# Two-layer transformer block with forgetting attention, retention and memory attention

A Trainium2 kernel in raw Bass, and a series of changes to it. Each change is traced through the code, then its result is given.

Every engine runs its own loop over `DEPTH` = 2 layers. The sync queue loads weight chunks into `stage`; the scalar engine takes row sums of squares, the high fp16 parts, SiLU and exponentials, and the vector engine takes the low parts, rotary embedding, scaling and gating. GPSIMD turns sums of squares into inverse RMS values and reduces maxima across partitions. The tensor engine runs projection units in the two banks of `pj` and transposes in the two banks of `tr`. Semaphores hold running counts: a consumer waits for a value such as `l * N_TR + u + 1`, and the release counts `pj_free`, `tr_free` and `s_free` are seeded with `CR` = 2 so that two slots start free.

## The inputs

The reference program's inputs, by name, type and shape:

~~~text
x: float32 [1, 1024, 1024]
mem: float32 [1, 256, 1024]
w_in: float32 [2, 1024, 3592]
b_f: float32 [2, 8]
w_out: float32 [2, 1024, 1024]
w_mem_kv: float32 [2, 1024, 512]
pre_norm: float32 [2, 1024]
post_norm: float32 [2, 1024]
mem_norm: float32 [2, 1024]
~~~

## The kernel

This version passes the check below. Parts that the changes do not touch are left out, as marked.

~~~python
from contextlib import ExitStack
import concourse.bass as bass
from concourse import mybir
F32 = mybir.dt.float32
F16 = mybir.dt.float16
BF16 = mybir.dt.bfloat16
I32 = mybir.dt.int32
ALU = mybir.AluOpType
ACT = mybir.ActivationFunctionType
AX = mybir.AxisListType
RMAX = bass.bass_isa.ReduceOp.max
P = 128
D = 1024
S = 1024
DEPTH = 2
HD = 64
N_MEM = 256
FOX, RET, MEM = 8, 4, 4
EPS = 1e-6
ND = D // P
NT = S // P
NMT = N_MEM // P
HALF = S // 512
FOX_W, RET_W, MEM_W = FOX * HD, RET * HD, MEM * HD
C_FF = 4 * FOX_W
C_RQ = C_FF + FOX
C_RK = C_RQ + RET_W
C_RZ = C_RK + 2 * RET_W
C_MQ = C_RZ + RET_W
C_MZ = C_MQ + MEM_W
MKV, FFRQ, RKRV, RZ, MQ, MZ, FQ, FK, FV, FZ, WO0, WO1 = range(12)
G_PRE, G_MEM, G_ONE = range(3)
CHUNKS = [(2 * MEM_W, 0, G_MEM), (FOX + RET_W, C_FF, G_PRE), (2 * RET_W, C_RK, G_PRE), (RET_W, C_RZ, G_PRE),
          (MEM_W, C_MQ, G_PRE), (MEM_W, C_MZ, G_PRE), (FOX_W, 0, G_PRE), (FOX_W, FOX_W, G_PRE),
          (FOX_W, 2 * FOX_W, G_PRE), (FOX_W, 3 * FOX_W, G_PRE), (512, 0, G_ONE), (512, 512, G_ONE)]
NCH = len(CHUNKS)
_USES = [("mk", 2), ("mv", NMT), ("ffrq", NT), ("rkrv", NT), ("rz", NT), ("mq", 4), ("mo", MEM), ("mz", NT),
         ("fq", 8), ("fk", 8), ("fv", NT), ("fo", FOX), ("fz", NT), ("wo0", NT), ("wo1", NT)]
PJ = {}
N_PJ = 0
# ... lines 41 to 44 left out
TR_NORM = 0
TR_RET = TR_NORM + 2 * (NMT + NT)
TR_F = TR_RET + 2 * NT
TR_ATT = TR_F + 2
ITEMS = [(0, h, t, NMT) for h in range(MEM) for t in range(NT)] + \
        [(1, h, t, t + 1) for h in range(FOX) for t in range(NT)]
N_MI = MEM * NT
N_IT = len(ITEMS)
ITEM_TR = []
# ... lines 54 to 57 left out
TR_Y = _u
N_TR = TR_Y + 2 * NT
assert N_TR % 2 == 0 and N_IT % 2 == 0
CR = 2
def n_full(u):
    return u - min(max(u - PJ["mo"], 0), MEM) - min(max(u - PJ["fo"], 0), FOX)
N_FULL = n_full(N_PJ)
def n_hi(u):
    return u - min(max(u - TR_RET, 0), TR_ATT - TR_RET)
N_HI = n_hi(N_TR)
SPLIT = [PJ["mk"], PJ["mk"] + 1] + [PJ["mv"] + i for i in range(NMT)] + [PJ["mq"] + i for i in range(4)] + \
        [PJ["fq"] + i for i in range(8)] + [PJ["fk"] + i for i in range(8)] + [PJ["fv"] + i for i in range(NT)]
N_SPLIT = len(SPLIT)
NAT = [(PJ["mk"] + i, 8) for i in range(2)] + [(PJ["mq"] + i, 4) for i in range(4)] + \
      [(PJ["fq"] + i, 4) for i in range(8)] + [(PJ["fk"] + i, 8) for i in range(8)]
NAT_AT = {u: v for v, (u, _) in enumerate(NAT)}
NAT_LAYER = 16 * sum(n for v, (_, n) in enumerate(NAT) if v % 2 == 0)
assert NAT_LAYER == 16 * sum(n for v, (_, n) in enumerate(NAT) if v % 2 == 1)
def nat_count(u):
    v = NAT_AT[u]
    return 16 * sum(n for w, (_, n) in enumerate(NAT) if w <= v and w % 2 == v % 2)
N_Z = 3 * NT
N_SS = NMT + 2 * NT
def build(nc, x, mem, w_in, b_f, w_out, w_mkv, g_pre, g_post, g_mem, tables, masks, out):
    ctx = ExitStack()
    with ctx:
        def sb(name, shape, dt=F32):
            return ctx.enter_context(nc.sbuf_tensor(name, shape, dt))
        def sem(name):
            return ctx.enter_context(nc.semaphore(name))
        hT = sb("hT", [P, 2, ND, S], F16)
        stage = sb("stage", [P, ND, 512])
        wp = sb("wp", [P, 2, 2, ND, 512], F16)
        y = sb("y", [P, NT, D])
        cb = sb("cb", [P, 2, S])
        tp = sb("tp", [P, 2, S])
        pt = sb("pt", [P, 2, 2, S], F16)
        region = sb("region", [P, 16384])
        tab = sb("tab", [P, 1164])
        msk = sb("msk", [P, 2, P], BF16)
        fcol = sb("fcol", [P, NT, FOX])
        fabs = sb("fabs", [P, NT, FOX])
# ... lines 100 to 130 left out
        def words(a, n, rows=P):
            return region[0:rows, a:a + n]
# ... lines 133 to 156 left out
        pj = ctx.enter_context(nc.psum_tensor("pj", [P, 2, 512], F32))
        tr = ctx.enter_context(nc.psum_tensor("tr", [P, 2, 512], F32))
        sp = ctx.enter_context(nc.psum_tensor("sp", [P, 2, S], F32))
        ret_a, ret_o, ret_kv = sp[:, 0, 0:512], sp[:, 0, 512:1024], sp[0:HD, 1, 0:256]
        cdram = nc.dram_tensor("c_rows", (FOX, S), F32, kind="Internal").ap()
# ... lines 162 to 212 left out
        def chunk_src(l, c):
            width, c0, _ = CHUNKS[c]
            w = w_mkv if c == MKV else (w_out if c >= WO0 else w_in)
            return w.rearrange("l (p t) n -> l p t n", p=P)[l, :, :, c0:c0 + width]
        x_rows = x.rearrange("b (t p) d -> (b t) p d", p=P)
        mem_rows = mem.rearrange("b (t p) d -> (b t) p d", p=P)
        out_rows = out.rearrange("b (t p) d -> (b t) p d", p=P)
        block = ctx.enter_context(nc.Block())
        @block.sync
        def _(q):
            def load_w(l, c):
                q.wait_ge(w_ok, l * NCH + c + 1)
                q.sem_inc(held, 1)
                q.dma_start(stage[:, :, 0:CHUNKS[c][0]], chunk_src(l, c)).then_inc(w_in_sb, 16)
            def spread(l, u, dst, k_like, head0, s0, n):
                slot = NAT_AT[u] % 2
                q.wait_ge(pj_free, l * N_PJ + u + 1 + CR)
                for b in range(2):
                    rows = slice(HD * b, HD * b + HD)
                    hi, lo = pt[rows, slot, 0, 0:n], pt[rows, slot, 1, 0:n]
                    h = head0 + b
                    if k_like:
                        for a, part in ((0, hi), (1, lo)):
                            for r in range(2):
                                q.dma_start(dst[HD * r:HD * r + HD, h, a, s0:s0 + n], part).then_inc(stk_in[slot], 16)
                    else:
                        q.dma_start(dst[0:HD, h, s0:s0 + n], hi).then_inc(stk_in[slot], 16)
                        q.dma_start(dst[HD:P, h, s0:s0 + n], lo).then_inc(stk_in[slot], 16)
            q.dma_start(tab[:], tables).then_inc(tab_in, 16)
            q.dma_start(msk[:], masks).then_inc(tab_in, 16)
            q.dma_start(out_rows[0:NT // 2], x_rows[0:NT // 2]).then_inc(st_out[0], 16)
            q.dma_start(out_rows[NT // 2:NT], x_rows[NT // 2:NT]).then_inc(st_out[1], 16)
            with q.Fori(0, DEPTH) as l:
                load_w(l, MKV)
                for i in range(2):
                    q.wait_ge(st_out[i], l * 16 * (NT // 2) + 16)
                for g, src in ((G_PRE, g_pre), (G_MEM, g_mem)):
                    q.dma_start(gcol[:, g, :], src.rearrange("l (p t) -> l p t", p=P)[l]).then_inc(g_in, 16)
                q.dma_start(bfb[:], b_f[l].partition_broadcast(P)).then_inc(g_in, 16)
                load_w(l, FFRQ)
                for i in range(2):
                    spread(l, PJ["mk"] + i, mkst, True, 2 * i, 0, N_MEM)
                load_w(l, RKRV)
                load_w(l, RZ)
                load_w(l, MQ)
# ... lines 258 to 277 left out
                q.wait_ge(s_free, l * N_IT + N_IT + CR)
                q.dma_start(gpost, g_post[l].partition_broadcast(P)).then_inc(gp_in, 16)
                load_w(l, WO1)
                q.wait_ge(pj_free, l * N_PJ + PJ["wo0"] + CR)
                for s in range(2):
                    q.dma_start(tp[:, s, :], out_rows[s]).then_inc(xr_in[s], 16)
                for s in range(NT):
                    q.wait_ge(out_ok, l * NT + s + 1)
                    q.dma_start(out_rows[s], tp[:, s % 2, :]).then_inc(st_out[s % 2], 16)
                    if s + 2 < NT:
                        q.wait_ge(st_out[s % 2], l * 16 * (NT // 2) + 16 * (s // 2) + 32)
                        q.dma_start(tp[:, s % 2, :], out_rows[s + 2]).then_inc(xr_in[s % 2], 16)
            for i in range(2):
                q.wait_ge(st_out[i], 16 + DEPTH * 16 * (NT // 2))
            q.wait_ge(c_out, 16 * DEPTH)
        @block.gpsimd
        def _(pool):
            pool.memset(negh[:], -0.5)
            pool.memset(ones1[:], 1.0)
            pool.memset(gcol[:, G_ONE, :], 1.0).then_inc(consts, 1)
            def chunk_max(l, c):
                pool.wait_ge(amax_p, l * NCH + c + 1)
                pool.sem_inc(held, 1)
                pool.partition_all_reduce(amax[:], pmax[:], P, RMAX).then_inc(amax_a, 1)
            def inv_rms(l, j):
                pool.wait_ge(ss_ok, l * N_SS + j + 1)
                pool.sem_inc(held, 1)
                pool.tensor_scalar(msq[:, j:j + 1], ssq[:, j:j + 1], 1.0 / D, EPS, ALU.mult, ALU.add)
                pool.drain()
                pool.tensor_tensor(rstd[:, j:j + 1], msq[:, j:j + 1], negh[:, 0:1], ALU.pow).then_inc(rstd_ok, 1)
            pool.wait_ge(consts, 1)
            with pool.Fori(0, DEPTH) as l:
                for j in range(NMT + NT):
                    inv_rms(l, j)
                    if j == 3:
                        chunk_max(l, MKV)
                chunk_max(l, FFRQ)
                chunk_max(l, RKRV)
                chunk_max(l, RZ)
                for s in range(NT):
                    pool.wait_ge(gss_ok, l * NT + s + 1)
                    pool.sem_inc(held, 1)
                    pool.tensor_scalar(gms[:, s, :], gss[:, s, :], 1.0 / HD, EPS, ALU.mult, ALU.add)
                    pool.drain()
                    pool.tensor_tensor(gnr[:, s, :], gms[:, s, :], negh[:], ALU.pow).then_inc(gnr_ok, 1)
                for c in range(MQ, NCH):
                    chunk_max(l, c)
                for j in range(NMT + NT, N_SS):
                    inv_rms(l, j)
        @block.scalar
        def _(act):
            def prep(l, c, k):
                if not 3 <= k <= 6:
                    return
                width, slot = CHUNKS[c][0], c % 2
                if k == 3:
                    act.wait_ge(w_scale, l * NCH + c + 1)
                    if c >= 2:
                        act.wait_ge(pj_full, l * N_FULL + n_full(LAST[c - 2] + 1))
                for dt in (2 * (k - 3), 2 * (k - 3) + 1):
                    last = act.activation(wp[:, slot, 0, dt, 0:width], stage[:, dt, 0:width], ACT.Copy,
                                          scale=gs[:, slot, dt:dt + 1])
                last.then_inc(w_hi, 1)
            def split_hi(l, u, dst, n):
                act.wait_ge(pj_full, l * N_FULL + n_full(u) + 1)
                if u in NAT_AT and NAT_AT[u] >= 2:
                    prev = NAT[NAT_AT[u] - 2][0]
                    act.wait_ge(stk_in[NAT_AT[u] % 2], l * NAT_LAYER + nat_count(prev))
                act.activation(dst, pj[:, u % 2, 0:n], ACT.Copy).then_inc(pj_hi, 1)
            def tr_split_hi(l, u, dst, shape_t):
                act.wait_ge(tr_full, l * N_TR + u + 1)
                n = shape_t * P
                src = tr[:, u % 2, 0:n]
                if len(dst.shape) == 3:
                    src = src.rearrange("p (t n) -> p t n", t=shape_t)
                act.activation(dst, src, ACT.Copy).then_inc(tr_hi, 1)
            def silu(l, u, c, width):
                act.wait_ge(pj_full, l * N_FULL + n_full(u) + 1)
                act.activation(tp[:, u % 2, 0:width], pj[:, u % 2, 0:width], ACT.Silu,
                               scale=unsc[:, c:c + 1]).then_inc(silu_ok, 1)
            def attend(l, i0, n_items):
                for i in range(i0, i0 + n_items + 1):
                    if i < i0 + n_items:
                        kind, h, t, nk = ITEMS[i]
                        act.wait_ge(nm_ok, l * N_IT + i + 1)
                        act.activation(tp[:, i % 2, 0:nk * P], tp[:, i % 2, 0:nk * P], ACT.Exp,
                                       bias=nm[:, i % 4:i % 4 + 1], scale=sc2[:, kind, 0:1],
                                       accum_out=rs[:, h % 2, t:t + 1]).then_inc(p_ok, 1)
                    if i > i0:
                        j = i - 1
                        nk = ITEMS[j][3]
                        if j - 2 >= i0:
                            act.wait_ge(pv_done, l * N_IT + j - 1)
                        for b, u in enumerate(ITEM_TR[j]):
                            w = min(4, nk - 4 * b)
                            tr_split_hi(l, u, pt[:, j % 2, 0, 512 * b:512 * b + w * P], w)
            act.wait_ge(tab_in, 32)
            with act.Fori(0, DEPTH) as l:
                def load_rows(j):
                    src = mem_rows[j] if j < NMT else out_rows[j - NMT]
                    act.dma_start(tp[:, j % 2, :], src).then_inc(xt_in[j % 2], 16)
                for i in range(2):
                    act.wait_ge(st_out[i], l * 16 * (NT // 2) + 16)
                load_rows(0)
                load_rows(1)
                for j in range(NMT + NT + 1):
                    if j < NMT + NT:
                        act.wait_ge(xt_in[j % 2], l * 16 * ((NMT + NT) // 2) + 16 * (j // 2) + 16)
                        if j >= 1:
                            act.wait_ge(ss_ok, l * N_SS + j)
                        act.activation(junk, tp[:, j % 2, :], ACT.Square,
                                       accum_out=ssq[:, j:j + 1]).then_inc(ss_ok, 1)
                    if j >= 1:
                        m = j - 1
# ... lines 392 to 409 left out
                for k in range(NT):
                    prep(l, RZ, k)
                act.wait_ge(fa_ok, l + 1)
                act.activation(fabs[:], fabs[:], ACT.Exp, scale=-1.0).then_inc(fe_ok, 1)
                act.wait_ge(fe_ok, l + 1)
                act.activation(fabs[:], fabs[:], ACT.Ln, bias=1.0).then_inc(fl_ok, 1)
                for s in range(NT):
                    silu(l, PJ["rz"] + s, RZ, RET_W)
# ... lines 418 to 439 left out
                for s in range(NT + 1):
                    if s < NT:
                        silu(l, PJ["fz"] + s, FZ, FOX_W)
                        prep(l, WO0, s)
                    if s >= 1:
                        for b in range(2):
                            tr_split_hi(l, TR_Y + 2 * (s - 1) + b, hT[:, 0, 4 * b:4 * b + 4, (s - 1) * P:s * P], 4)
                for s in range(NT):
                    prep(l, WO1, s)
                for s in range(NT):
                    j = NMT + NT + s
                    act.wait_ge(o_ok, l * NT + s + 1)
                    act.wait_ge(ss_ok, l * N_SS + j)
                    act.activation(words(8192, 1024), ost[:, s, :], ACT.Square,
                                   accum_out=ssq[:, j:j + 1]).then_inc(ss_ok, 1)
        @block.tensor
        def _(pe):
            def open_unit(l, u):
                pe.wait_ge(pj_free, l * N_PJ + u + 1)
            def rows_unit(l, u, c, lhs, t, c0, n):
                open_unit(l, u)
                for dt in range(ND):
                    for a, b in ((0, 0), (0, 1), (1, 0)):
                        last = pe.matmul(pj[:, u % 2, 0:n], lhs[:, a, dt, t * P:t * P + P],
                                         wp[:, c % 2, b, dt, c0:c0 + n],
                                         start=(dt == 0 and a + b == 0), stop=(dt == ND - 1 and a == 1))
                last.then_inc(pj_full, 1)
            def cols_unit(l, u, c, rhs, e0, s0, n):
                open_unit(l, u)
                for dt in range(ND):
                    for a, b in ((0, 0), (0, 1), (1, 0)):
                        last = pe.matmul(pj[:, u % 2, 0:n], wp[:, c % 2, a, dt, e0:e0 + P],
                                         rhs[:, b, dt, s0:s0 + n],
                                         start=(dt == 0 and a + b == 0), stop=(dt == ND - 1 and a == 1))
                last.then_inc(pj_full, 1)
            def chunk_ready(l, c):
                pe.wait_ge(w_ok, l * NCH + c + 2)
            def transposes(l, u, srcs, rows=P):
                pe.wait_ge(tr_free, l * N_TR + u + 1)
                if rows != P:
                    pe.sem_inc(held, 1)
                for k, src in enumerate(srcs):
                    last = pe.transpose(tr[0:rows, u % 2, k * P:k * P + P], src, ident)
                last.then_inc(tr_full, 1)
            def ret_out(l, s):
                pe.wait_ge(ra_ok, l * NT + s + 1)
                if s > 0:
                    pe.wait_ge(state_ok, l * NT + s)
                    pe.wait_ge(ro_free, l * NT + s)
                r = s % 2
                for h in range(RET):
                    e = slice(h * HD, h * HD + HD)
                    last = pe.matmul(ret_o[:, e], aT[:, r, h * P:h * P + P], rv[:, r, e], start=True, stop=True)
                if s > 0:
                    for h in range(RET):
                        e = slice(h * HD, h * HD + HD)
                        last = pe.matmul(ret_o[:, 256 + h * HD:256 + h * HD + HD], qkT[:, r, 0, h * P:h * P + P],
                                         state[:, r, e], start=True, stop=True)
                last.then_inc(ro_full, 1)
            def ret_transposes(l, s):
                pe.wait_ge(kr_ok, l * NT + s + 1)
                transposes(l, TR_RET + 2 * s, [qr[:, s, h * HD:h * HD + HD] for h in range(RET)], HD)
                transposes(l, TR_RET + 2 * s + 1, [kr[:, s % 2, h * HD:h * HD + HD] for h in range(RET)], HD)
            def ret_scores(l, s):
                r = s % 2
# ... lines 505 to 529 left out
            def item_transposes(l, i):
                pe.wait_ge(p_ok, l * N_IT + i + 1)
                nk = ITEMS[i][3]
                for b, u in enumerate(ITEM_TR[i]):
                    transposes(l, u, [tp[:, i % 2, k * P:k * P + P] for k in range(4 * b, min(nk, 4 * b + 4))])
            def item_values(l, i):
                kind, h, t, nk = ITEMS[i]
                u = (PJ["fo"] if kind else PJ["mo"]) + h
                if t == 0:
                    open_unit(l, u)
                pe.wait_ge(tr_free, l * N_TR + ITEM_TR[i][-1] + 1 + CR)
                v = fvs if kind else mvs
                o = pj[:, u % 2, t * HD:t * HD + HD]
                e = slice(h * HD, h * HD + HD)
                for k in range(nk):
                    for a, b in ((0, 0), (0, 1), (1, 0)):
                        last = pe.matmul(o, pt[:, i % 2, a, k * P:k * P + P], v[:, b, k, e],
                                         start=(k == 0 and a + b == 0), stop=(k == nk - 1 and a == 1))
                last.then_inc(pv_done, 1)
            def attend(l, i0, n_items):
                end = i0 + n_items
                for i in range(i0, end + 3):
                    if i < end:
                        item_scores(l, i)
                    if i0 <= i - 3:
                        item_values(l, i - 3)
                    if i0 <= i - 1 < end:
                        item_transposes(l, i - 1)
            pe.wait_ge(tab_in, 32)
            with pe.Fori(0, DEPTH) as l:
                for j in range(NMT + NT):
                    pe.wait_ge(xh_ok, l * (NMT + NT) + j + 1)
                    for b in range(2):
                        transposes(l, TR_NORM + 2 * j + b,
                                   [tp[:, j % 2, k:D:ND] for k in range(4 * b, 4 * b + 4)])
                pe.wait_ge(tr_free, l * N_TR + TR_RET + CR)
                chunk_ready(l, MKV)
                for i in range(2):
                    cols_unit(l, PJ["mk"] + i, MKV, memT, i * P, 0, N_MEM)
                for i in range(NMT):
                    rows_unit(l, PJ["mv"] + i, MKV, memT, i, MEM_W, MEM_W)
                chunk_ready(l, FFRQ)
                for s in range(NT):
                    rows_unit(l, PJ["ffrq"] + s, FFRQ, hT, s, 0, FOX + RET_W)
                chunk_ready(l, RKRV)
                for s in range(NT + 2):
                    if s < NT:
                        rows_unit(l, PJ["rkrv"] + s, RKRV, hT, s, 0, 2 * RET_W)
                    if s >= 2:
                        ret_out(l, s - 2)
# ... lines 580 to 626 left out
        def _(dve):
# ... lines 628 to 657 left out
            def power_of_two(up, down, m):
                dve.tensor_scalar(down.bitcast(I32), m.bitcast(I32), 0x7F800000, None, ALU.bitwise_and)
                dve.drain()
                dve.tensor_scalar(up.bitcast(I32), down.bitcast(I32), -1.0, float(0x7F000000), ALU.mult, ALU.add)
                dve.drain()
            def split_lo(l, u, hi, lo, n):
                dve.wait_ge(pj_hi, l * N_SPLIT + SPLIT.index(u) + 1)
                dve.tensor_tensor(lo, pj[:, u % 2, 0:n], hi, ALU.subtract).then_inc(pj_free, 1)
            def tr_split_lo(l, u, hi, lo, w):
                dve.wait_ge(tr_hi, l * N_HI + n_hi(u) + 1)
                src = tr[:, u % 2, 0:w * P]
                if len(hi.shape) == 3:
                    src = src.rearrange("p (t n) -> p t n", t=w)
                dve.tensor_tensor(lo, src, hi, ALU.subtract).then_inc(tr_free, 1)
            def gate(l, u, z, s, c0, width):
                dve.wait_ge(silu_ok, l * N_Z + z + 1)
                yv = y[:, s, c0:c0 + width]
                dve.tensor_tensor(yv, yv, tp[:, u % 2, 0:width], ALU.mult).then_inc(pj_free, 1)
            def rotary(src, dst, scale):
                s8 = src.rearrange("p (h j) -> p h j", j=32)
                dve.scalar_tensor_tensor(rot[:, 0, :].rearrange("p (h j) -> p h j", j=32), s8, scale, cos_now,
                                         ALU.mult, ALU.mult)
                last = dve.scalar_tensor_tensor(rot[:, 1, :].rearrange("p (h j) -> p h j", j=32), s8, scale, sin_now,
                                                ALU.mult, ALU.mult)
                return last
            def rotary_sum(dst):
                t1 = rot[:, 0, :].rearrange("p (h two j) -> p h two j", two=2, j=32)
                t2 = rot[:, 1, :].rearrange("p (h two j) -> p h two j", two=2, j=32)
                d = dst.rearrange("p (h two j) -> p h two j", two=2, j=32)
                dve.tensor_tensor(d[:, :, 0, :], t1[:, :, 0, :], t2[:, :, 1, :], ALU.subtract)
                return dve.tensor_tensor(d[:, :, 1, :], t1[:, :, 1, :], t2[:, :, 0, :], ALU.add)
            def heads(ap):
                return ap.rearrange("p (h e) -> p h e", h=RET)
            def over_head(col, n=P):
                return col.unsqueeze(2).to_broadcast([n, RET, HD])
            def item_max(l, i, i0):
# ... lines 694 to 707 left out
            def head_out(l, i):
# ... lines 709 to 718 left out
                dve.tensor_tensor(y[:, :, c0:c0 + HD], pj[:, u % 2, :].rearrange("p (t e) -> p t e", t=NT),
                                  rec[:, r, :].unsqueeze(2).to_broadcast([P, NT, HD]), ALU.mult).then_inc(pj_free, 1)
            def attend(l, i0, n_items):
                end = i0 + n_items
# ... lines 723 to 735 left out
            def attention_scale(kind, cq, ck):
                dve.tensor_scalar(sc2[:, kind, 0:1], unsc[:, cq:cq + 1], unsc[:, ck:ck + 1], HD ** -0.5,
                                  ALU.mult, ALU.mult)
                dve.tensor_scalar(sc2[:, kind, 2:3], sval[:, cq:cq + 1], sval[:, ck:ck + 1], -(HD ** 0.5),
                                  ALU.mult, ALU.mult)
                dve.drain()
                dve.tensor_scalar(sc2[:, kind, 1:2], sc2[:, kind, 0:1], -1.0, None, ALU.mult)
                dve.drain()
            dve.wait_ge(consts, 1)
            dve.sem_inc(pj_free, CR)
            dve.sem_inc(tr_free, CR)
            dve.sem_inc(s_free, CR)
            dve.sem_inc(w_ok, 1)
            dve.wait_ge(tab_in, 32)
            with dve.Fori(0, DEPTH) as l:
                dve.wait_ge(g_in, l * 48 + 48)
                dve.scalar_tensor_tensor(gabs[:], gcol[:], -1.0, gcol[:], ALU.mult, ALU.max).then_inc(gabs_ok, 1)
                for j in range(NMT + NT + 1):
                    if j < NMT + NT:
                        dve.wait_ge(rstd_ok, l * N_SS + j + 1)
                        dve.tensor_scalar(tp[:, j % 2, :], tp[:, j % 2, :], rstd[:, j:j + 1], None,
                                          ALU.mult).then_inc(xh_ok, 1)
                    if j >= 1:
                        m = j - 1
                        for b in range(2):
                            t_, c_ = (memT, m) if m < NMT else (hT, m - NMT)
# ... lines 762 to 774 left out
                for s in range(NT):
                    u = PJ["ffrq"] + s
                    dve.drain()
                    dve.wait_ge(pj_full, l * N_FULL + n_full(u) + 1)
                    cos_now = cos_t[:, 32 * s:32 * s + 32].unsqueeze(1).to_broadcast([P, 2 * RET, 32])
                    sin_now = sin_t[:, 32 * s:32 * s + 32].unsqueeze(1).to_broadcast([P, 2 * RET, 32])
                    dve.scalar_tensor_tensor(fcol[:, s, :], pj[:, u % 2, 0:FOX], unsc[:, FFRQ:FFRQ + 1], bfb[:],
                                             ALU.mult, ALU.add)
                    rotary(pj[:, u % 2, FOX:FOX + RET_W], None, unsc[:, FFRQ:FFRQ + 1]).then_inc(pj_free, 1)
                    dve.drain()
                    rotary_sum(qr[:, s, :])
                    prep(l, RKRV, s)
                dve.drain()
                dve.scalar_tensor_tensor(fabs[:], fcol[:], -1.0, fcol[:], ALU.mult, ALU.max).then_inc(fa_ok, 1)
                dve.tensor_scalar(sc2[:, 0, 0:1], unsc[:, RKRV:RKRV + 1], HD ** -0.5, None, ALU.mult)
                dve.drain()
                for s in range(NT + 3):
                    if 2 <= s < NT + 2:
                        n = s - 2
                        r = n % 2
                        dve.wait_ge(ro_full, l * NT + n + 1)
                        if n == 0:
                            dve.tensor_copy(ro[:, r, :], ret_o[:, 0:256]).then_inc(ro_free, 1)
                        else:
                            dve.tensor_tensor(heads(rcr), heads(ret_o[:, 256:512]), over_head(xi_c), ALU.mult)
                            dve.drain()
                            dve.tensor_tensor(ro[:, r, :], ret_o[:, 0:256], rcr, ALU.add).then_inc(ro_free, 1)
                        dve.drain()
                        dve.tensor_tensor(rsq, ro[:, r, :], ro[:, r, :], ALU.mult)
                        dve.drain()
                        dve.tensor_reduce(gss[:, n, :], heads(rsq), AX.X, ALU.add).then_inc(gss_ok, 1)
                    if s < NT:
                        u = PJ["rkrv"] + s
                        r = s % 2
                        dve.drain()
                        dve.wait_ge(pj_full, l * N_FULL + n_full(u) + 1)
                        cos_now = cos_t[:, 32 * s:32 * s + 32].unsqueeze(1).to_broadcast([P, 2 * RET, 32])
                        sin_now = sin_t[:, 32 * s:32 * s + 32].unsqueeze(1).to_broadcast([P, 2 * RET, 32])
                        rotary(pj[:, u % 2, 0:RET_W], None, sc2[:, 0, 0:1])
                        dve.tensor_scalar(rv[:, r, :], pj[:, u % 2, RET_W:2 * RET_W], unsc[:, RKRV:RKRV + 1], None,
                                          ALU.mult).then_inc(pj_free, 1)
                        dve.drain()
                        rotary_sum(kr[:, r, :])
                        dve.drain()
                        dve.tensor_tensor(heads(kz[:, r, :]), heads(kr[:, r, :]), over_head(zeta_c),
                                          ALU.mult).then_inc(kr_ok, 1)
                    if s >= 3:
                        n = s - 3
# ... lines 823 to 872 left out
                attention_scale(1, FQ, FK)
                dve.tensor_scalar(crow, crow, sc2[0:FOX, 1, 2:3], None, ALU.mult).then_inc(crow_ok, 1)
                for i in range(8):
                    sl = NAT_AT[PJ["fk"] + i] % 2
# ... lines 877 to 882 left out
                for s in range(NT + 1):
                    if s < NT:
# ... lines 885 to 891 left out
                        power_of_two(ysc[:, one], yun[:, one], ymax[:, one])
                        dve.tensor_scalar(y[:, s, :], y[:, s, :], ysc[:, one], None, ALU.mult).then_inc(ys_ok, 1)
                        prep(l, WO0, s)
                    if s >= 1:
# ... lines 896 to 901 left out
                for s in range(NT):
                    u = PJ["wo0"] + s
                    dve.wait_ge(pj_full, l * N_FULL + n_full(u) + 1)
                    dve.tensor_scalar(ost[:, s, 0:512], pj[:, u % 2, :], fo[:, 0, s:s + 1], None,
                                      ALU.mult).then_inc(pj_free, 1)
                    prep(l, WO1, s)
                dve.tensor_scalar(fo[:, 1, :], yun[:], unsc[:, WO1:WO1 + 1], None, ALU.mult)
                dve.drain()
                dve.wait_ge(gp_in, l * 16 + 16)
                for s in range(NT + 1):
                    if s < NT:
                        u = PJ["wo1"] + s
                        dve.wait_ge(pj_full, l * N_FULL + n_full(u) + 1)
                        dve.tensor_scalar(ost[:, s, 512:1024], pj[:, u % 2, :], fo[:, 1, s:s + 1], None,
                                          ALU.mult).then_inc(pj_free, 1)
                        dve.drain().then_inc(o_ok, 1)
                    if s >= 1:
                        n = s - 1
                        j = NMT + NT + n
                        dve.wait_ge(rstd_ok, l * N_SS + j + 1)
                        dve.scalar_tensor_tensor(ost[:, n, :], ost[:, n, :], rstd[:, j:j + 1], gpost, ALU.mult,
                                                 ALU.mult)
# ... lines 924 to 927 left out
LAST = {MKV: PJ["mv"] + NMT - 1, FFRQ: PJ["ffrq"] + 7, RKRV: PJ["rkrv"] + 7, RZ: PJ["rz"] + 7, MQ: PJ["mq"] + 3,
        MZ: PJ["mz"] + 7, FQ: PJ["fq"] + 7, FK: PJ["fk"] + 7, FV: PJ["fv"] + 7, FZ: PJ["fz"] + 7,
        WO0: PJ["wo0"] + 7, WO1: PJ["wo1"] + 7}
def shape_tables():
    import numpy as np
    half = HD // 2
    freqs = (np.float32(10000.0) ** (-np.arange(half, dtype=np.float32) / np.float32(half))).astype(np.float32)
    ang = np.arange(S, dtype=np.float32)[:, None] * freqs[None, :]
    to_rows = lambda a: a.reshape(NT, P, half).transpose(1, 0, 2).reshape(P, NT * half)
    lg = np.log(1.0 - 2.0 ** (-5.0 - np.arange(RET, dtype=np.float64)))
    idx = np.arange(P, dtype=np.float64)
    diff = idx[None, :] - idx[:, None]
    decay = np.where(diff >= 0, np.exp(lg[:, None, None] * np.maximum(diff, 0)), 0.0)
    zeta = np.exp(lg[None, :] * (P - 1 - idx)[:, None])
    xi = np.exp(lg[None, :] * (idx + 1)[:, None])
    dc = np.broadcast_to(np.exp(lg * P)[None, :], (P, RET))
    return np.concatenate([to_rows(np.cos(ang)), to_rows(np.sin(ang)), decay.transpose(1, 0, 2).reshape(P, RET * P),
                           zeta, xi, dc, np.eye(P)], axis=1).astype(np.float32)
def shape_masks():
    import ml_dtypes
    import numpy as np
    causal = np.where(np.arange(P)[None, :] <= np.arange(P)[:, None], 0.0, -1e30)
    return np.stack([np.eye(P), causal], axis=1).astype(ml_dtypes.bfloat16)
_INS = ['x', 'mem', 'w_in', 'b_f', 'w_out', 'w_mem_kv', 'pre_norm', 'post_norm', 'mem_norm']
def kernel(**inputs):
    import numpy as _np
    import concourse.bacc as _bacc
    from concourse import mybir as _mybir
    from concourse.bass_utils import run_bass_kernel_spmd as _run
    nc = _bacc.Bacc("TRN2", target_bir_lowering=False, num_devices=1)
    arrays, args = {}, []
    feed = [(n, _np.ascontiguousarray(inputs[n])) for n in _INS] + [("tables", shape_tables()), ("masks", shape_masks())]
    for name, a in feed:
        arrays[f"in_{name}"] = a
        args.append(nc.dram_tensor(f"in_{name}", a.shape, _mybir.dt.from_np(a.dtype), kind="ExternalInput").ap())
    args.append(nc.dram_tensor("out_0", (1, S, D), _mybir.dt.float32, kind="ExternalOutput").ap())
    build(nc, *args)
    r = _run(nc, [arrays], core_ids=[0])
    return r.results[0]["out_0"]
~~~

## The check

Each version is built for the chip and then run in the instruction-level simulator with its race detector on. The run must end, and the outputs must be finite and agree with the reference within bounds. A version can fail by a data race (a PSUM bank conflict among them), a semaphore race, a deadlock, NaN or inf, wrong values, a read of memory that it has not written, or a refusal by the build. The simulator fills memory that was never written with NaN and refuses most reads of bytes that still belong to an earlier tile.

## Change 1, to the kernel above

~~~diff
--- before.py
+++ after.py
@@ -449,7 +449,6 @@
                 for s in range(NT):
                     j = NMT + NT + s
                     act.wait_ge(o_ok, l * NT + s + 1)
-                    act.wait_ge(ss_ok, l * N_SS + j)
                     act.activation(words(8192, 1024), ost[:, s, :], ACT.Square,
                                    accum_out=ssq[:, j:j + 1]).then_inc(ss_ok, 1)
         @block.tensor
@@ -477,7 +476,7 @@
             def transposes(l, u, srcs, rows=P):
                 pe.wait_ge(tr_free, l * N_TR + u + 1)
                 if rows != P:
-                    pe.sem_inc(held, 1)
+                    pe.nop()
                 for k, src in enumerate(srcs):
                     last = pe.transpose(tr[0:rows, u % 2, k * P:k * P + P], src, ident)
                 last.then_inc(tr_full, 1)
~~~

The change removes the scalar engine's wait on `ss_ok` before the last `ACT.Square` loop's activations and replaces `pe.sem_inc(held, 1)` in `transposes` with `pe.nop()`. Two things are to be checked: whether successive activations writing `words(8192, 1024)` and raising `ss_ok` stay ordered without that wait, and whether the `kr_ok` and `tr_free` waits still precede the transposes of `qr` and `kr`.

Activation `s` of the last scalar loop writes 1024 squares to `words(8192, 1024)` on all partitions and its sum to `ssq[:, j:j + 1]`; activation `s + 1` writes the same 1024 words. The wait left is `o_ok` at `l * NT + s + 1`, raised by `dve.drain().then_inc(o_ok, 1)`. In its iteration 1 the vector engine raises `o_ok` for the second time before it reaches the `rstd_ok` wait for `n` = 0. So `o_ok` can stand at 2 while activation 0 still runs, and nothing tells activation 1 that it has finished. Queue order does not: the Trainium skill, page "ScalarE: Activation LUTs", measures back-to-back activations overlapping by about 93 ns.

At the second place `pe.nop()` leaves the `kr_ok` and `tr_free` waits ahead of the transposes, and no printed wait names `held`. That place holds.

The write to `region` at `s` = 1 is thus unordered against the write at `s` = 0, a data race. No printed line reads these squares and the sums go to separate columns, so a chip would lose nothing; the simulator's rule is what breaks.

Verdict: it fails with a data race.

Result: the version failed with a data race.

~~~text
RaceCondition: Single-core race (core 0)
WRITE(region) without proper synchronization with prior op WRITE(region) which is Activation instruction #435, but this WRITE is only synchronized with Activation instructions through #434.
Prior Instruction I-2396 : ACT Activation wait:S[o_ok]>=R[Activation_tmp_2393] out=[dt.float32@region_set+8192:[[16384, 128], [1, 1024]], dt.float32@ssq_set+10:[[18, 128], [1, 1]]] in=[dt.float32@region_set:[[16384, 128], [1, 1024]], 0, 1, 0] func=ActivationFunctionType.Square  update:S[ss_ok]++1
Current Instruction I-2400 : ACT Activation wait:S[o_ok]>=R[Activation_tmp_2397] out=[dt.float32@region_set+8192:[[16384, 128], [1, 1024]], dt.float32@ssq_set+11:[[18, 128], [1, 1]]] in=[dt.float32@region_set+1024:[[16384, 128], [1, 1024]], 0, 1, 0] func=ActivationFunctionType.Square  update:S[ss_ok]++1
~~~

## Change 2, to the kernel above

~~~diff
--- before.py
+++ after.py
@@ -78,7 +78,7 @@
     return 16 * sum(n for w, (_, n) in enumerate(NAT) if w <= v and w % 2 == v % 2)
 N_Z = 3 * NT
 N_SS = NMT + 2 * NT
-def build(nc, x, mem, w_in, b_f, w_out, w_mkv, g_pre, g_post, g_mem, tables, masks, out):
+def build(nc, x, mem, w_in, b_f, w_out, w_mkv, g_pre, g_post, g_mem, tables, out):
     ctx = ExitStack()
     with ctx:
         def sb(name, shape, dt=F32):
@@ -239,7 +239,6 @@
                         q.dma_start(dst[0:HD, h, s0:s0 + n], hi).then_inc(stk_in[slot], 16)
                         q.dma_start(dst[HD:P, h, s0:s0 + n], lo).then_inc(stk_in[slot], 16)
             q.dma_start(tab[:], tables).then_inc(tab_in, 16)
-            q.dma_start(msk[:], masks).then_inc(tab_in, 16)
             q.dma_start(out_rows[0:NT // 2], x_rows[0:NT // 2]).then_inc(st_out[0], 16)
             q.dma_start(out_rows[NT // 2:NT], x_rows[NT // 2:NT]).then_inc(st_out[1], 16)
             with q.Fori(0, DEPTH) as l:
@@ -293,6 +292,13 @@
         @block.gpsimd
         def _(pool):
             pool.memset(negh[:], -0.5)
+            pool.memset(msk[:], 0.0)
+            pool.drain()
+            pool.affine_select(out=ident_b, in_=ident_b, compare_op=ALU.not_equal, fill=1.0, base=0,
+                               pattern=[[-1, P]], channel_multiplier=1)
+            pool.affine_select(out=mask_b, in_=mask_b, compare_op=ALU.is_ge, fill=-1e30, base=0,
+                               pattern=[[-1, P]], channel_multiplier=1)
+            pool.drain()
             pool.memset(ones1[:], 1.0)
             pool.memset(gcol[:, G_ONE, :], 1.0).then_inc(consts, 1)
             def chunk_max(l, c):
@@ -371,7 +377,7 @@
                         for b, u in enumerate(ITEM_TR[j]):
                             w = min(4, nk - 4 * b)
                             tr_split_hi(l, u, pt[:, j % 2, 0, 512 * b:512 * b + w * P], w)
-            act.wait_ge(tab_in, 32)
+            act.wait_ge(tab_in, 16)
             with act.Fori(0, DEPTH) as l:
                 def load_rows(j):
                     src = mem_rows[j] if j < NMT else out_rows[j - NMT]
@@ -555,7 +561,8 @@
                         item_values(l, i - 3)
                     if i0 <= i - 1 < end:
                         item_transposes(l, i - 1)
-            pe.wait_ge(tab_in, 32)
+            pe.wait_ge(consts, 1)
+            pe.wait_ge(tab_in, 16)
             with pe.Fori(0, DEPTH) as l:
                 for j in range(NMT + NT):
                     pe.wait_ge(xh_ok, l * (NMT + NT) + j + 1)
@@ -746,7 +753,7 @@
             dve.sem_inc(tr_free, CR)
             dve.sem_inc(s_free, CR)
             dve.sem_inc(w_ok, 1)
-            dve.wait_ge(tab_in, 32)
+            dve.wait_ge(tab_in, 16)
             with dve.Fori(0, DEPTH) as l:
                 dve.wait_ge(g_in, l * 48 + 48)
                 dve.scalar_tensor_tensor(gabs[:], gcol[:], -1.0, gcol[:], ALU.mult, ALU.max).then_inc(gabs_ok, 1)
@@ -943,11 +950,6 @@
     dc = np.broadcast_to(np.exp(lg * P)[None, :], (P, RET))
     return np.concatenate([to_rows(np.cos(ang)), to_rows(np.sin(ang)), decay.transpose(1, 0, 2).reshape(P, RET * P),
                            zeta, xi, dc, np.eye(P)], axis=1).astype(np.float32)
-def shape_masks():
-    import ml_dtypes
-    import numpy as np
-    causal = np.where(np.arange(P)[None, :] <= np.arange(P)[:, None], 0.0, -1e30)
-    return np.stack([np.eye(P), causal], axis=1).astype(ml_dtypes.bfloat16)
 _INS = ['x', 'mem', 'w_in', 'b_f', 'w_out', 'w_mem_kv', 'pre_norm', 'post_norm', 'mem_norm']
 def kernel(**inputs):
     import numpy as _np
@@ -956,7 +958,7 @@
     from concourse.bass_utils import run_bass_kernel_spmd as _run
     nc = _bacc.Bacc("TRN2", target_bir_lowering=False, num_devices=1)
     arrays, args = {}, []
-    feed = [(n, _np.ascontiguousarray(inputs[n])) for n in _INS] + [("tables", shape_tables()), ("masks", shape_masks())]
+    feed = [(n, _np.ascontiguousarray(inputs[n])) for n in _INS] + [("tables", shape_tables())]
     for name, a in feed:
         arrays[f"in_{name}"] = a
         args.append(nc.dram_tensor(f"in_{name}", a.shape, _mybir.dt.from_np(a.dtype), kind="ExternalInput").ap())
~~~

The change drops the `masks` input and builds `msk` on GPSIMD with a memset and two `affine_select` calls, lowering the `tab_in` waits to 16 and adding a `consts` wait on the tensor engine. Two things are to be checked: whether the selects reproduce the identity and causal values of `shape_masks`, and whether `consts` at 1 implies that `msk` is complete before any engine reads it.

`shape_masks` stacked `np.eye(P)` and a plane that is 0.0 where column ≤ row and -1e30 elsewhere. Now `msk` is zeroed, and each select evaluates `base` + 1·p − i for partition p and column i. With `ALU.not_equal` the zero stays except where p − i = 0, which takes 1.0: the identity. With `ALU.is_ge` the zero stays where p ≥ i, and the rest takes -1e30: the causal plane. A `pool.drain()` separates the memset from the selects.

The second `pool.drain()` stands after both selects and before the `gcol` memset that carries `.then_inc(consts, 1)`. The Trainium skill, page "PSUM — Partial Sum Buffer", states that a drain waits for the engine to go fully idle, so `consts` at 1 means a finished `msk`. The tensor engine waits for it before its layer loop.

`tab_in` now has one source, the `tab` load, worth 16. All three waits, on scalar, tensor and vector, ask for 16, a full count. `feed` supplies ten inputs and `out` follows, matching the shortened `build` signature.

Verdict: it passes the check.

Result: the version passed the check.

## Change 3, to the kernel above

~~~diff
--- before.py
+++ after.py
@@ -746,7 +746,7 @@
             dve.sem_inc(tr_free, CR)
             dve.sem_inc(s_free, CR)
             dve.sem_inc(w_ok, 1)
-            dve.wait_ge(tab_in, 32)
+            dve.wait_ge(tab_in, 16)
             with dve.Fori(0, DEPTH) as l:
                 dve.wait_ge(g_in, l * 48 + 48)
                 dve.scalar_tensor_tensor(gabs[:], gcol[:], -1.0, gcol[:], ALU.mult, ALU.max).then_inc(gabs_ok, 1)
~~~

Before its layer loop, the vector engine now waits for `tab_in` at 16 instead of 32, while both the `tab` and `msk` loads still add 16 each. Two things are to be checked: whether `tab_in` at 16 can be reached only once all of `tab` has landed, and whether other waits order the vector engine's reads of `cos_t`, `sin_t`, `zeta_c` and `xi_c` behind that load.

`tab_in` has two sources on the sync queue, issued one after the other with no wait between: the `tab` load adds 16 and the `msk` load adds 16. `tab` is 128 rows of 1164 words, spread over 16 DMA engines at 8 rows each, and `msk` is spread likewise. Each engine adds 1 per load when its own share has landed, and the engines finish independently. A count of 16 can be eight engines through both loads, with 64 rows of `tab` still missing. `dve.wait_ge(tab_in, 16)` thus cannot tell which load it saw: either one can satisfy it, which is a semaphore race at this wait.

The vector engine reads `cos_t` and `sin_t` first in the `ffrq` loop, after its `pj_full` wait; `zeta_c` and `xi_c` come later. `pj_full` is raised by matmuls that follow `pe.wait_ge(tab_in, 32)`, so those reads do stand behind the whole `tab` load.

A chip would therefore read landed tables. The simulator's rule on a wait that two unordered increments can meet is what this version breaks.

Verdict: it fails with a semaphore race.

Result: the version failed with a semaphore race.

~~~text
SemaphoreRace: DVE (I-8158) waits for semaphore $101 tab_in >= 16, which can be met by SP (I-52) (incremented it to 16) and also by SP (I-53) (incremented it to 32): on hardware the wait may pass after either.
~~~
